# A change to a kernel

A Trainium2 kernel in raw Bass. Each change is traced through the code before it is run; then its result is given, and at the end why.

## The inputs

From the reference program:

~~~python
D_MODEL = 2048
BATCH = 1
SEQ = 256
DEPTH = 2
HEAD_DIM = 128
ATTN_WIDTH = D_MODEL // 2
N_Q_HEADS = ATTN_WIDTH // HEAD_DIM
N_KV_HEADS = max(1, N_Q_HEADS // 4)
GQA_GROUP = N_Q_HEADS // N_KV_HEADS
KV_WIDTH = N_KV_HEADS * HEAD_DIM
WINDOW = 128
BLOCK = 128
GMLP_WIDTH = D_MODEL - ATTN_WIDTH
GMLP_HEAD_DIM = 128
N_GMLP_HEADS = GMLP_WIDTH // GMLP_HEAD_DIM
CHUNK = 128
IN_WIDTH = ATTN_WIDTH + 2 * KV_WIDTH + 2 * GMLP_WIDTH
D_FF = 5632
CONV_WIDTH = 3
ROPE_THETA = 10000.0
EPS = 1e-6
MASK_VALUE = -1e30
DEPTH_2 = 1
CTX_LEN = 256
GRID_W = 64
N_MOD = 6
D_MIX = D_MODEL
HY_W = D_MIX // 2
HY_GROUPS = 8
HY_ORDER = 2
HY_PROJ = (HY_ORDER + 1) * HY_W
HY_CONV = 3
HY_POS_EMB = 33
HY_FILT_H = 64
HY_TARGET = 1e-2
HY_FAST = 0.3
HY_SLOW = 1.5
SSD_W = D_MIX - HY_W
SSD_HEADDIM = 64
SSD_HEADS = SSD_W // SSD_HEADDIM
SSD_GROUPS = 2
SSD_HPG = SSD_HEADS // SSD_GROUPS
SSD_STATE = 128
SSD_CONV = 3
SSD_CHUNK = 128
SSD_XBC = SSD_W + 2 * SSD_GROUPS * SSD_STATE
def setup_inputs(seed=0):
    out = dict(first_inputs(seed))
    for name, value in second_inputs(seed + 1).items():
        if name != "x":
            out[name + "_2"] = value
    return out
def setup_inputs(seed=0):
    import zlib
    import numpy as np
    out = dict(_drawn_inputs(seed))
    spreads = {}
    factors = {'norm1_g': 3.058,
     'q_norm_g': 8.0,
     'k_norm_g': 8.0,
     'sink': 8.0,
     'sgu_ln_g': 8.0,
     'sgu_ln_b': 8.0,
     'b_s': 7.067,
     'attn_out_g': 5.664,
     'sgu_out_g': 5.943,
     'norm2_g': 5.311,
     'conv_b': 8.0,
     'ctx_2': 6.403,
     'c_ctx_2': 8.0,
     'norm1_w_2': 11.172,
     'hy_conv_b_2': 37.171,
     'filt_freq_2': 2.672,
     'hy_norm_w_2': 56.856,
     'ssd_conv_b_2': 64.0,
     'ssd_d_2': 64.0,
     'ssd_norm_w_2': 56.0,
     'norm2_w_2': 11.215}
    for name, (base, spread) in spreads.items():
        noise = np.random.default_rng([zlib.crc32(name.encode()), seed]).standard_normal(out[name].shape)
        drawn = base * np.exp(spread * noise) if base else spread * noise
        out[name] = jnp.asarray(drawn.astype(out[name].dtype))
    for name, factor in factors.items():
        out[name] = (out[name] * factor).astype(out[name].dtype)
    return out
~~~

## The kernel

This version passes the check below. Parts that the changes do not touch are left out, as marked.

~~~python
import math
import numpy as np
D, TOK, TT, P = 2048, 256, 2, 128
KT = D // P
CH = 512
NS = 4
HD, NQ, NKV = 128, 8, 2
DFF = 5632
FT = DFF // P
NPAIR = DFF // CH
EPS = 1e-6
HYW = SSW = 1024
HY_EMB, HY_HID = 33, 64
NH, PH = 16, 64
SEG = 64
DFF2 = 8192
def shape_constants():
# ... lines 18 to 43 left out
    for name, m in (("dft", [np.cos(ang), np.sin(ang)]), ("idft", [np.cos(ang).T / TOK, np.sin(ang).T / TOK])):
        c[name] = np.stack([v.astype(f32).reshape(TT, P, TOK).transpose(1, 0, 2) for v in m], 1).copy()
    return c
def program(nc, t, out):
# ... lines 48 to 60 left out
    def sbt(name, shape, dtype=F32, at=None):
        return sb(name, shape, dtype, at)[0]
# ... lines 63 to 65 left out
        r, at = sb(f"w_raw{s}", [P, 4, CH])
# ... lines 67 to 69 left out
        r, at = sb(f"w_hi{s}", [P, 4, CH], F32R)
# ... lines 71 to 81 left out
    silu_c = sbt("silu_c", [P, 2, KT])
# ... lines 83 to 98 left out
    scale2 = sbt("scale2", [P, 3, KT])
# ... lines 100 to 106 left out
    in_hl, U = sb("in_hl", [P, 2, KT, TOK], F32R)
# ... lines 108 to 176 left out
    at = lambda kb: U + int(kb * 1024)
    in_f = sbt("in_f", [P, KT, TOK], at=at(16))
    hc_h = sbt("hc_h", [P, KT, TOK], F32R, at(64))
    hc_f = sbt("hc_f", [P, KT, TOK], at=at(48))
    hc_l = sbt("hc_l", [P, KT, TOK], F32R, at(48))
# ... lines 182 to 187 left out
    ctx_sb = sbt("ctx_sb", [P, TT, D], at=at(88))
    yB = [sbt(f"yB{i}", [P, TT, CH], at=at(32 + 4 * i)) for i in range(2)]
    cvB = [sbt(f"cvB{i}", [P, 4, TOK], at=at(40 + 4 * i)) for i in range(2)]
    yC = [sbt(f"yC{i}", [P, TT, CH], at=at(32 + 4 * i)) for i in range(2)]
    cvC = [sbt(f"cvC{i}", [P, 4, TOK], at=at(40 + 4 * i)) for i in range(2)]
    hy = [sbt(f"hy{i}", [P, TT, HYW], at=at(64 + 8 * i)) for i in range(3)]
    xs = [sbt(f"xs_{n}", [P, TT, SSW], at=at(88 + 8 * i)) for i, n in enumerate(("x", "ctx"))]
    zg = sbt("zg", [P, TT, SSW], at=at(96))
    states = sbt("states", [P, 2, SSW], at=at(104))
    bcT = sbt("bcT", [P, 4, TOK], at=at(48))
    b_ctx = sbt("b_ctx", [P, TT, TOK], at=at(52))
    dtn = [sbt(f"dt_{n}", [P, 4, 32], at=at(54 + i / 2)) for i, n in enumerate(
        ("raw", "abs", "exp", "w", "w2", "series", "relu", "dt", "da", "cum", "wc"))]
    dt_raw, dt_abs, dt_exp, dt_w, dt_w2, dt_q, dt_relu, dt_v, dt_da, dt_cum, dt_wc = dtn
    dt_T = sbt("dt_T", [32, 2, TOK], at=at(48))
    xw = [sbt(f"xw{i}", [P, TT, SSW], at=at(72 + 8 * i)) for i in range(2)]
# ... lines 204 to 214 stand in the diff
    flt_w = sbt("flt_w", [HY_HID, 2, FC], at=at(106))
    flt_b = [sbt(f"flt_b{i}", [P, FC], at=at((108, 111)[i])) for i in range(2)]
    flt_r = sbt("flt_r", [P, FC], at=at(110))
    Yf = [[sbt(f"Yf{c}{i}", [P, TT, CH], at=at(32 + 8 * c + 4 * i)) for i in range(2)] for c in range(2)]
    Yt = [sbt(f"Yt{i}", [P, TT, CH], at=at(48 + 4 * i)) for i in range(2)]
    hy_sq = sbt("hy_sq", [P, TT, HYW], at=at(0))
    feats = sbt("feats_sb", [HY_EMB, TOK], at=at(104))
    hdn_a, hdn_n = sbt("hdn_a", [HY_HID, TOK], at=at(105)), sbt("hdn_n", [HY_HID, TOK], at=at(106))
    hdn = [sbt("hdn0", [HY_HID, TOK], at=at(107)), sbt("hdn1", [HY_HID, TOK], at=at(109))]
    g_rows = [sbt(f"g_rows{i}", [P, D], at=at(104)) for i in range(2)]
    g_diags = [sbt(f"g_diag{i}", [P, 4, P], at=(at_junk2, at_sum0)[i]) for i in range(2)]
    g_diag = g_diags[0]
    hid_h = sbt("hid_h", [P, KT, TOK], F32R, at(32))
    hid_l = sbt("hid_l", [P, KT, TOK], F32R, at(48))
    n2_f = sbt("n2_f", [P, KT, TOK], at=at(32))
# ... lines 230 to 240 left out
    ps = lambda n: nc.alloc_psum_tensor(n, [P, CH], F32)
    acc = [[ps(f"acc{p}{i}") for i in range(TT)] for p in range(2)]
# ... lines 243 to 248 left out
    w_free = [[sem(f"w_free{s}_{h}") for h in range(2)] for s in range(NS)]
    acc_free = [sem(f"acc_free{p}") for p in range(2)]
# ... lines 251 to 295 left out
    def spread(after, first):
        order = []
        for n in range(11):
            order.append(f"p{n}")
            if n in after:
                order.append(f"a{first + after.index(n)}")
        return order
    def halves(slots, first):
        return {i: (first + k // 2, k % 2) for k, i in enumerate(slots)}
# ... lines 305 to 307 left out
    DN_ADA = [halves(TWO_IN, 24), halves(FOUR_IN, 26), halves(THREE_IN, 30), halves(THREE_IN, 33)]
    DN_TOTAL = {(0, 0): 5, (1, 5): 6, (2, 5): 7, (3, 8): 8}
    DN_KT = [8, 9, 0, 1, 2, 3, 4, 5, 6, 7, 10]
# ... lines 311 to 315 left out
    for l in range(2):
        for stage, orders in (("in", IN_ORDER), ("o", O_ORDER), ("up", None), ("dn", DN_ORDER)):
            if orders is None:
# ... lines 319 to 322 left out
                continue
            for c, order in enumerate(orders):
# ... lines 325 to 366 left out
    def val(engine, v):
        return v if isinstance(v, int) else engine.snap(v)
    def up_iterations(engine, l, pair):
        pair(0, None, UP_AT[l] % NS, UP_AT[l] // NS + 1, l * ADA_LAYER + ADA_SINGLE // 4, 2, None)
        at0 = UP_AT[l] + UP_L
        with engine.Fori(0, (NPAIR - 1) // 2) as jj:
            j = engine.snap(jj * 2 + 1)
            rb = engine.snap(jj * (2 * UP_L // NS) + (at0 // NS + 1))
            i = engine.snap(jj + (l * ADA_LAYER + ADA_UP // 4))
            pair(j, engine.snap(jj * 2), at0 % NS, rb, i, 0, engine.snap(jj + (l * ADA_LAYER + ADA_UP // 4 - 1)))
            pair(engine.snap(jj * 2 + 2), j, at0 % NS + UP_L, rb, i, 2, None)
# ... lines 378 to 389 left out
    DT = 3
    SHARED = 4
    FIRST = [0, 4, 8, 12] + [13 + 5 * c for c in range(8)]
    OUT0 = FIRST[-1] + 5
    OUT = [(0, 2), (0, 3), (1, 2), (1, 3), (0, 0), (0, 1), (1, 0), (1, 1)] + [(c, k) for c in (2, 3) for k in range(4)]
    OUT_FIRST = [min(n for n in range(16) if OUT[n][0] == c) for c in range(4)]
    OUT_LAST = [max(n for n in range(16) if OUT[n][0] == c) for c in range(4)]
    MLP0 = OUT0 + 16
    MLP_ORDER = []
    for n in range(32):
        MLP_ORDER.append(f"p{n}")
        if n % 6 == 2 and n < 24:
            MLP_ORDER.append(f"a{n // 6}")
    MLP_L = len(MLP_ORDER)
    MLP_ADA = {6 * k + 1 + h: (k, h) for k in range(4) for h in range(2)}
    MLP_TOTAL, MLP_MOD, MLP_DIAG, MLP_SPREAD, MLP_ROWS = 22, 23, 24, 25, 26
    assert MLP_L % NS == 0
    def mlp_at(what):
        return MLP0 + MLP_ORDER.index(what)
    def mlp_product(n):
# ... lines 410 to 416 stand in the diff
    def pieces_of(j):
        return [(FIRST[j] + i, q) for i, q in enumerate([0] if j == DT else range(4) if j < SHARED else (0, 1, None, 2, 3))]
    def ring(n, q=0):
        return n % NS, q * (MLP_L // NS) + (R2 + n // NS)
    def numbered(names, first):
        return {n: (i % 2, first + i // 2) for i, n in enumerate(names)}
    HY_CH = range(SHARED, SHARED + 6)
    conv_jobs = [(n, s) for n in range(3) for s in "xc"] + [(n, "x") for n in HY_CH]
    tiles_of = lambda job: 2 if job == (2, "c") else 4
    def back_units(job):
        return 0 if job == (2, "x") else 1 if job == (2, "c") else 2
    FLT_A = [-4, -1, 2, 4, 6, 8, 10, 12]
    FLT_B = [-3, 0, 3, 5, 7, 9, 11, 13]
    order = ["tab", "tab2", "f1", "f2"] + [("ctx", i) for i in range(8)]
    order += [("nm", 0)] + [("x", i) for i in range(6)] + [("nm", 1), ("x", 6), ("x", 7), ("nm", 2)]
    NM_AHEAD = {("F", 0, "c"): 3, ("B", 0, "c"): 4, ("F", 1, "c"): 5, ("B", 1, "c"): 6, ("F", 2, "x"): 7}
    for n in list(range(3)) + list(HY_CH):
        streams = "xc" if n < 3 else "x"
        for way, units in (("F", lambda s: tiles_of((n, s)) // 2), ("B", lambda s: back_units((n, s)))):
            for s in streams:
# ... lines 437 to 447 left out
    for n in range(SHARED):
        uses[0].append(("in", n, "c"))
        uses[1].append(("in", n, "x"))
    for n in range(SHARED, 12):
# ... lines 452 to 455 left out
    for z, pairs in enumerate(Z_PAIRS):
        for m, p in enumerate(pairs):
# ... lines 458 to 461 left out
    USES = {u: (p, counts[p] + i) for p in range(2) for i, u in enumerate(uses[p])}
# ... lines 463 to 470 left out
    SIDE = [{u: k for k, u in enumerate(side_uses[b])} for b in range(2)]
    def z_banks(z, m):
        p = Z_PAIRS[z][m]
        return acc[p] if p < 2 else [tb[UNITS["z", z, i][0]] for i in range(TT)]
    hid_banks = [[*acc[0], *acc[1]], [*tb, *side]]
    sum_banks, SUM_AT = [tb, acc[0], acc[1]], [1, 2, 1, 0]
# ... lines 477 to 483 left out
    def conv_dest(n, s, i):
        if n < 2:
            return xs["xc".index(s)][:, i, n * CH:(n + 1) * CH]
        return hy[(n - SHARED) // 2][:, i, (n % 2) * CH:(n % 2 + 1) * CH]
# ... lines 488 to 500 left out
    def _(sp):
        def piece(src, s, r, n=4):
            for h in range(2):
                ks = slice(2 * h, min(2 * h + 2, n))
                sp.wait_ge(w_free[s][h], r)
# ... lines 506 to 529 left out
        for l in range(2):
            def ada_load(a):
                piece(rows(w_ada2, a % 4 * CH, 4, (l * ADA_LAYER + a // 4) * CH), *place(ADA_AT[l, a]))
            for c, col in enumerate(IN_COLS):
# ... lines 534 to 572 left out
            for c in range(4):
                if (l, c) == (1, 1):
# ... lines 575 to 577 left out
                    for i, name in enumerate(("filt_freq_2", "filt_b1_2", "filt_b2_2")):
# ... lines 579 to 595 left out
        def piece2(n, src):
            s, r = ring(n)
# ... lines 598 to 622 left out
        for j, (col, _, _) in enumerate(CHUNKS):
            if j == DT:
                s, r = ring(FIRST[j])
                for h in range(2):
                    sp.wait_ge(w_free[s][h], r)
                    sp.dma_start(dt_view(raw[s], h), w_in_b[h * D // 2:(h + 1) * D // 2, col:col + 32].rearrange("(k p) n -> p k n", p=P)).then_inc(w_loaded[s][h], 16)
                filter_moves(FIRST[j])
                continue
            for n, s in pieces_of(j):
                if n < 2:
                    continue
# ... lines 634 to 644 left out
        for n in (2, 3):
            for h in range(2):
                sp.wait_ge(w_free[ring(OUT0 + n)[0]][h], ring(OUT0 + n)[1])
        sp.wait_ge(k_stored, 16 * 16)
        for o in range(2):
# ... lines 650 to 652 left out
            if o == 0:
                sp.dma_start(idft[:], t["idft"]).then_inc(idft_in, 16)
# ... lines 655 to 660 left out
        with sp.Fori(0, 4) as q:
            r = sp.snap(q * (MLP_L // NS) + R2)
            for m, what in enumerate(MLP_ORDER):
# ... lines 664 to 704 left out
    def _(act_):
# ... lines 706 to 736 left out
        def x_squares(l, stage, c, junk):
            p, count = ACC[l, stage, c]
            act_.drain()
            act_.wait_ge(acc_free[p], count + 2)
            for i in range(TT):
                square_sum(x_sb[:, i, ds(c * CH, CH)], x_parts[:, i, ds(c, 1)], junk).then_inc(x_sq, 1)
        def whole_hi(names, full, dst, kt0):
            for i, u in enumerate(names):
# ... lines 745 to 751 left out
        def whole_features(names, full, dst):
            for i, u in enumerate(names):
# ... lines 754 to 775 left out
        nc.scalar.activation(silu_c[:].rearrange("p a k -> p (a k)"), tb[0][:, 0:32], ACT.Silu).then_inc(t_free[0], 1)
# ... lines 777 to 782 left out
        for l in range(2):
# ... lines 784 to 800 left out
            for c in range(7):
# ... lines 802 to 848 left out
                sl, r = product_place(l, "in", c, 3)
                act_.wait_ge(w_free[sl][1], r + 1)
                if c == 0:
                    act_.wait_ge(rstd, l * 8 + 1)
                for i in range(TT):
                    src, root = acc[p][i], x_rstd[:, i:i + 1]
                    if c == 0:
                        nc.scalar.activation(qk[:, i, 8:10].rearrange("p h d -> p (h d)"), src[:, 0:256], ACT.Copy, scale=root)
                        nc.scalar.activation(v_sb[:, i], src[:, 256:512], ACT.Copy, scale=root).then_inc(acc_free[p], 1)
                    elif c < 3:
                        nc.scalar.activation(qk[:, i, 4 * c - 4:4 * c].rearrange("p h d -> p (h d)"), src[:], ACT.Copy, scale=root).then_inc(acc_free[p], 1)
                    else:
                        dst = gv if c < 5 else gu
                        o = CH * ((c - 3) % 2)
                        nc.scalar.activation(dst[:, i, o:o + CH], src[:], ACT.Gelu_apprx_tanh, scale=root).then_inc(acc_free[p], 1)
# ... lines 864 to 891 left out
            def gate_values(sl, r):
                act_.wait_ge(w_free[sl][1], r + 1)
                for k in range(TT):
                    nc.scalar.activation(y[1][:, k], acc[l][k][:], ACT.Copy, scale=x_rstd[:, k:k + 1]).then_inc(acc_free[l], 1)
            def up_pair(j, before, off, rb, i, q0, total):
# ... lines 897 to 899 left out
                def product_done(n):
                    sl, r = up_place(off, rb, f"p{n}")
                    act_.wait_ge(w_free[sl][1], r + 1)
# ... lines 903 to 914 left out
                for k in range(TT):
                    nc.scalar.activation(y[0][:, k], acc[1 - l][k][:], ACT.Copy, scale=x_rstd[:, k:k + 1]).then_inc(acc_free[1 - l], 1)
# ... lines 917 to 921 left out
                nc.scalar.activation(cv[0][:], cv[0][:], ACT.Silu).then_inc(silu_s, 1)
# ... lines 923 to 957 left out
        def split_hi2(n, q=0):
            s, r = ring(n, q)
            for h in range(2):
                act_.wait_ge(w_loaded[s][h], r * 16)
                v = (lambda w: dt_view(w, h)) if n == FIRST[DT] else lambda w: w[:, 2 * h:2 * h + 2]
# ... lines 963 to 977 left out
        def back2(n, s):
            for i in range(back_units((n, s))):
                b, k = UNITS["B", n, s, i]
                act_.wait_ge(t_full[b], k)
                if (n, s) == (2, "c"):
                    nc.scalar.activation(b_ctx[:].rearrange("p t n -> p (t n)"), tb[b][:], ACT.Silu).then_inc(t_free[b], 1)
                else:
                    nc.scalar.activation(conv_dest(n, s, i), tb[b][:], ACT.Silu if n < 3 else ACT.Copy).then_inc(t_free[b], 1)
# ... lines 986 to 990 left out
        for j in range(12):
            for n, s in pieces_of(j):
                if n + 2 not in ADA2 and n + 2 >= NS:
                    split_hi2(n + 2)
                if s is None:
                    continue
                if j in (1, 2):
                    (centre2, back2)[s // 2](j - 1, "xc"[s % 2])
                if j > SHARED and j <= SHARED + 6 and s % 2 == 0:
                    (centre2, back2)[s // 2](j - 1, "x")
                if j == SHARED and s < 2:
                    centre2(2, "xc"[s])
                if (j, s) == (SHARED, 1):
# ... lines 1004 to 1006 left out
                    nc.scalar.activation(bcT[:], cvB[0][:], ACT.Silu).then_inc(bc_s, 1)
                if (j, s) == (SHARED, 2):
# ... lines 1009 to 1013 left out
                    for i, m in enumerate((1, 3, 4)):
                        a = nc.scalar.activation(masks_r[:, i], masks[:, m], ACT.Copy)
                    a.then_inc(masks_s, 1)
                if (j, s) == (SHARED, 3):
                    back2(2, "c")
                if (j, s) == (SHARED + 1, 1):
                    act_.wait_ge(side_full[0], SIDE[0]["cum"] + 1)
                    nc.scalar.activation(dt_cum[:].rearrange("p t h -> p (t h)"), side[0][:, 0:P], ACT.Exp).then_inc(side_free[0], 1)
                if j == SHARED + 2 and s % 2 == 1:
                    for g in range(2):
                        act_.wait_ge(side_full[g], SIDE[g]["state", s // 2] + 1)
                        nc.scalar.activation(states[:, s // 2, g * CH:(g + 1) * CH], side[g][:], ACT.Copy).then_inc(side_free[g], 1)
            sl, r = ring(pieces_of(j)[-1][0])
            if j == DT:
                p, _ = USES["in", DT, "c"]
                act_.wait_ge(dt_ctx_s, 1)
                nc.scalar.activation(dt_T[:, 1], acc[p][0][0:32, 0:TOK], ACT.Copy).then_inc(acc_free[p], 1)
                p, _ = USES["in", DT, "x"]
# ... lines 1032 to 1037 stand in the diff
                for i in range(TT):
                    if j >= SHARED + 6:
                        o = (j - SHARED - 6) * CH
                        a = nc.scalar.activation(zg[:, i, o:o + CH], acc[p][i][:], ACT.Silu)
                    else:
                        cols = 256 if (j, st_) == (2, "c") else CH
                        a = nc.scalar.activation(conv_buffers(j, st_)[0][:, i, 0:cols], acc[p][i][:, 0:cols], ACT.Copy)
                a.then_inc(acc_free[p], 1)
        LE, ONES, GE, GT, LT = range(5)
        def low_steps(h, m):
            step = lambda i, d: da_l[:, i, ds(h + d * NH, 1)].bitcast(F32)
            nc.scalar.activation(dll[m][:, 0, 0:2 * P], masks[:, LE:ONES + 1].rearrange("p m q -> p (m q)"), ACT.Copy, scale=step(0, 0))
            nc.scalar.activation(dll[m][:, 0, 2 * P:], masks[:, LE], ACT.Copy, scale=step(1, 0))
            nc.scalar.activation(dll[m][:, 1, 0:2 * P], masks[:, ONES:GE + 1].rearrange("p m q -> p (m q)"), ACT.Copy, scale=step(1, 1))
            nc.scalar.activation(dll[m][:, 1, 2 * P:], masks[:, GE], ACT.Copy, scale=step(0, 1)).then_inc(dll_s, 1)
        def exponentials2(h, m):
            for d in range(2):
                b, k = UNITS["E", 0, d]
                if d == 0:
# ... lines 1057 to 1063 stand in the diff
            low_steps(m, m)
        for h in range(NH):
# ... lines 1066 to 1071 stand in the diff
            a.then_inc(gdiag_s, 1)
        gate_diagonal(0)
        gate_diagonal(1)
        for i in range(4):
            b, k = UNITS["g", i]
            act_.wait_ge(t_full[b], k)
            nc.scalar.activation(g_rows[0][:, i * CH:(i + 1) * CH], tb[b][:], ACT.Copy).then_inc(t_free[b], 1)
            if i < 2:
                gate_diagonal(i + 2)
        act_.wait_ge(gate2_s, 1)
        for i in range(TT):
            for g in range(2):
                square_sum2(xs[0][:, i, g * CH:(g + 1) * CH], ss2[:, 0, 2 * i + g:2 * i + g + 1])
        act_.drain().then_inc(ssd_sq, 1)
        for name, kt0, col in (("ssd", 8, V_SSD), ("hy", 0, V_HY)):
            if name == "hy":
# ... lines 1088 to 1121 left out
        def hidden(q, last):
            kq = q * 4 if last else act_.snap(q * 4)
            for n in range(32):
                if not (last and n >= 30):
                    s, r = ring(mlp_product(n + 2), q)
# ... lines 1127 to 1146 left out
        with act_.Fori(0, 3) as q:
# ... lines 1148 to 1161 left out
    def _(dve):
# ... lines 1163 to 1191 left out
        def add_to_x(l, stage, c, n):
            p, _ = ACC[l, stage, c]
            s, r = product_place(l, stage, 0 if stage == "o" else c, n)
            dve.wait_ge(w_free[s][1], r + 1)
            for i in range(TT):
                at = x_sb[:, i, ds(c * CH, CH)]
                nc.vector.tensor_tensor(at, at, acc[p][i][:], ALU.add).then_inc(acc_free[p], 1)
        nc.vector.memset(cond_rows[:], 0.0).then_inc(first_clear, 1)
        nc.vector.memset(staged[:], 0.0).then_inc(staged_clear, 1)
        for s in range(NS):
            for h in range(2):
                dve.sem_inc(w_free[s][h], 1)
        for s in (*acc_free, *t_free, act_s, ada_mod, gate_rows):
# ... lines 1205 to 1208 left out
        def whole(names, full, low, high, which, shift, kt0, done):
# ... lines 1210 to 1213 left out
            for i, u in enumerate(names):
# ... lines 1215 to 1224 left out
        def block_scales(which):
# ... lines 1226 to 1228 left out
            for m in which:
                kt, c, v = ((16, 0, V_N1), (16, 1, V_N1), (64, 0, V_N2))[m]
                nc.vector.scalar_tensor_tensor(scale2[:, m], mod[:, kt:kt + KT, c], 1.0, table2[:, v:v + KT], ALU.add, ALU.mult)
        def c_sums(dst, src, k0, n):
            for k in range(n):
                c = silu_c[:, 0, k0 + k:k0 + k + 1]
                if k0 + k == 0:
# ... lines 1236 to 1241 left out
        def ada_half(s, r, q, half, vectors):
# ... lines 1243 to 1254 left out
            dve.sem_inc(w_free[s][half], 1)
# ... lines 1256 to 1280 left out
        for l in range(2):
# ... lines 1282 to 1285 left out
            def evicted(c):
                p, count = ACC[l, "in", c]
                dve.wait_ge(acc_free[p], count + 2)
            def head_sums(heads, n, at, scale, bias):
                ss = head_ss[:, at:at + TT * n]
                nc.vector.tensor_tensor(squares[:, :, 0:n], qk[:, :, heads:heads + n], qk[:, :, heads:heads + n], ALU.mult)
                dve.drain()
                nc.vector.tensor_reduce(ss.rearrange("p (t h) -> p t h", t=TT), squares[:, :, 0:n], X_AXIS, ALU.add)
                dve.drain()
                return nc.vector.tensor_scalar(ss, ss, scale, bias, ALU.mult, ALU.add)
# ... lines 1296 to 1361 left out
            for c in range(7):
                for n in range(4):
# ... lines 1364 to 1379 left out
                    if (c, n) == (1, 1):
# ... lines 1381 to 1384 left out
                        head_sums(8, 2, 8, 1.0 / HD, EPS).then_inc(stat, 1)
# ... lines 1386 to 1390 left out
                    if (c, n) == (2, 0):
                        evicted(1)
                        head_sums(0, 4, 0, 1.0, HD * EPS).then_inc(stat, 1)
                    if (c, n) == (2, 1):
                        rope(0, 4, 0).then_inc(roped_s, 1)
                    if (c, n) == (3, 0):
                        evicted(2)
                        head_sums(4, 4, 12, 1.0, HD * EPS).then_inc(stat, 1)
# ... lines 1399 to 1446 left out
            for n in range(16):
# ... lines 1448 to 1457 left out
                if n in (2, 3):
                    k0 = 8 + 4 * (n - 2)
                    gained_lo(l, U_GT + 2 * (n - 2), 4, T_GO + 4 * (n - 2), 16 + k0, lambda kt: mix_low_(k0 + kt), lambda kt: mix_high(k0 + kt))
# ... lines 1461 to 1546 left out
        def split_lo2(n):
            s, r = ring(n)
            for h in range(2):
                dve.wait_ge(w_hi[s][h], r)
                v = (lambda w: dt_view(w, h)) if n == FIRST[DT] else lambda w: w[:, 2 * h:2 * h + 2]
# ... lines 1552 to 1616 left out
        def by_head(x):
            return x.rearrange("p t (h w) -> p t h w", w=PH)
        def per_head(x):
            return x.unsqueeze(3).to_broadcast([P, TT, NH, PH])
# ... lines 1621 to 1642 left out
        def filter_spectrum(s):
# ... lines 1644 to 1649 left out
            for m, dst in enumerate((flt_q, flt_h0)):
# ... lines 1651 to 1678 left out
        for j in range(12):
            for n, s in pieces_of(j):
                if n > 0:
                    filter_first(n)
                if n + 2 in ADA2:
                    i, q = ADA2[n + 2]
                    sl, r = ring(n + 2)
                    for h in range(2):
                        dve.wait_ge(w_loaded[sl][h], r * 16)
                        c_sums(ada_last[i - ADA_BLOCK], raw[sl][:, 2 * h:2 * h + 2], 4 * q + 2 * h, 2).then_inc(w_hi[sl][h], 1)
                        dve.drain().then_inc(w_lo[sl][h], 1)
                        dve.sem_inc(w_free[sl][h], 1)
                elif n + 2 >= NS:
                    split_lo2(n + 2)
                if (j, s) == (SHARED, 1):
# ... lines 1694 to 1696 left out
                if s is None:
                    continue
                if (j, s) == (SHARED + 4, 3):
# ... lines 1700 to 1702 left out
                if j == DT:
                    sl, r = ring(FIRST[DT])
                    dve.wait_ge(w_free[sl][1], r + 1)
                if j == SHARED and s < 2:
                    taps2(2, "xc"[s])
                if (j, s) == (SHARED, 3):
                    step_logs()
                if SHARED < j <= SHARED + 6 and s == 0:
                    taps2(j - 1, "x")
                if (j, s) == (SHARED + 1, 3):
# ... lines 1713 to 1717 left out
                if (j, s) == (11, 1):
# ... lines 1719 to 1722 left out
                    nc.vector.tensor_tensor(by_head(xs[0]), by_head(xs[0]),
                                            d_res[:].unsqueeze(1).to_broadcast([P, TT, NH]).unsqueeze(3).to_broadcast([P, TT, NH, PH]), ALU.mult)
        LE, ONES, GE, GT, LT = range(5)
        def masked_scores(g):
            dve.wait_ge(side_full[g], SIDE[g]["CB"] + 1)
            for d, blocks in enumerate((((0, 0, LE), (0, 1, None), (1, 1, LE)), ((1, 0, None), (1, 1, GE), (0, 0, GE)))):
                for n, (si, li, m) in enumerate(blocks):
                    o = cbm[:, g, d, n * P:(n + 1) * P]
                    src = side[g][:, si * TOK + li * P:si * TOK + (li + 1) * P]
                    if m is None:
                        a = nc.vector.tensor_copy(o, src)
                    else:
                        a = nc.vector.tensor_tensor(o, src, masks[:, m], ALU.mult)
            a.then_inc(side_free[g], 1)
        def head_steps(h, m):
            step = lambda i, d: da_h[:, i, ds(h + d * NH, 1)].bitcast(F32)
            nc.vector.tensor_scalar(dlh[m][:, 0, 0:2 * P], masks[:, LE:ONES + 1].rearrange("p m q -> p (m q)"), step(0, 0), None, ALU.mult)
            nc.vector.tensor_scalar(dlh[m][:, 0, 2 * P:], masks[:, LE], step(1, 0), None, ALU.mult)
            nc.vector.tensor_scalar(dlh[m][:, 1, 0:2 * P], masks[:, ONES:GE + 1].rearrange("p m q -> p (m q)"), step(1, 1), None, ALU.mult)
            nc.vector.tensor_scalar(dlh[m][:, 1, 2 * P:], masks[:, GE], step(0, 1), None, ALU.mult).then_inc(dlh_s, 1)
        def head_products(h, g, m):
            for d in range(2):
# ... lines 1745 to 1751 stand in the diff
        head_steps(1, 1)
        for g in range(2):
            masked_scores(g)
            dve.drain()
            with dve.Fori(0, 4 - g) as hp:
                for m in range(2):
                    head_products(dve.snap(hp * 2 + (8 * g + m)), g, m)
                    head_steps(dve.snap(hp * 2 + (8 * g + m + 2)), m)
        for m in range(2):
            head_products(NH - 2 + m, 1, m)
        block_scales((2,))
        for g in range(2):
            for i in range(TT):
                ch = slice(g * CH, (g + 1) * CH)
                for d in range(2):
                    dve.wait_ge(side_full[d], SIDE[d]["off", g, i] + 1)
                    nc.vector.tensor_tensor(off_t[d][:].rearrange("p (h w) -> p h w", w=PH), side[d][:].rearrange("p (h w) -> p h w", w=PH),
                                            dt_cum[:, i, d * NH + 8 * g:d * NH + 8 * g + 8].unsqueeze(2).to_broadcast([P, 8, PH]), ALU.mult).then_inc(side_free[d], 1)
# ... lines 1770 to 1774 left out
                a = nc.vector.tensor_tensor(xs[0][:, i, ch], xs[0][:, i, ch], acc[g][i][:], ALU.add)
            a.then_inc(acc_free[g], 1)
        dve.drain()
        nc.vector.tensor_tensor(xs[0][:], xs[0][:], zg[:], ALU.mult).then_inc(gate2_s, 1)
        def spectra(z):
            o, c = z // 2, z % 2
            ch = slice(c * CH, (c + 1) * CH)
            for m in range(2):
# ... lines 1783 to 1793 left out
                if Z_PAIRS[z][m] < 2:
                    a.then_inc(acc_free[Z_PAIRS[z][m]], 1)
# ... lines 1796 to 1850 left out
        for n in range(16):
            if n >= 2:
                split_lo2(OUT0 + n + 2)
            if n in OUT_LAST:
                sl, r = ring(OUT0 + n)
                dve.wait_ge(w_free[sl][1], r + 1)
                c = OUT_LAST.index(n)
                gated_add(0, c % 2, c, acc[c % 2], acc_free[c % 2])
# ... lines 1859 to 1875 left out
        def hidden(q, last):
            hq = 8 * q if last else dve.snap(q * 8)
            for n in range(32):
                if not (last and n >= 30):
                    s, r = ring(mlp_product(n + 2), q)
# ... lines 1881 to 1891 left out
                if n % NS == 3:
                    c, p = n // NS % 4, n // NS % 2
                    sl, r = ring(mlp_product(n), q)
                    if not (last and n == 31):
                        dve.wait_ge(w_free[sl][1], r + 1)
                    if n >= 16:
# ... lines 1898 to 1900 left out
                        elif last:
                            continue
# ... lines 1903 to 1917 left out
                if n in MLP_ADA:
                    k, h = MLP_ADA[n]
                    ada_half(*ring(mlp_at(f"a{k}"), q), k, h, 1)
# ... lines 1921 to 1940 left out
        with dve.Fori(0, 3) as q:
# ... lines 1942 to 1957 left out
    def _(pe):
        def product(p, s, r, high, low, k0, first, final):
            for k in range(4):
                kt = k0 + k
                if k % 2 == 0:
                    pe.wait_ge(w_lo[s][k // 2], r)
                for i in range(TT):
                    tok = slice(i * P, (i + 1) * P)
                    nc.tensor.matmul(acc[p][i][:], high(kt)[:, tok], hi[s][:, k], start=(kt == first), stop=False)
                    nc.tensor.matmul(acc[p][i][:], high(kt)[:, tok], lo[s][:, k], start=False, stop=False)
                    last = nc.tensor.matmul(acc[p][i][:], low(kt)[:, tok], hi[s][:, k], start=False, stop=(kt == final))
                if k % 2 == 1:
                    last.then_inc(w_free[s][k // 2], 1)
# ... lines 1971 to 1978 left out
        def turn(l, u, blocks):
            b, k = unit(l, u)
            pe.wait_ge(t_free[b], k)
            for i, src in enumerate(blocks):
# ... lines 1983 to 1991 left out
        def turn2(u, blocks, to=None):
            b = fill(u)
            for i, src in enumerate(blocks):
# ... lines 1995 to 2019 left out
        for l in range(2):
# ... lines 2021 to 2055 left out
            def take_acc(stage, c):
                p, count = ACC[l, stage, c]
                pe.wait_ge(acc_free[p], count)
                return p
            def added(stage, c):
                p, count = ACC[l, stage, c]
                pe.wait_ge(acc_free[p], count + 2)
# ... lines 2063 to 2068 left out
            for c in range(7):
                p = take_acc("in", c)
                for s in range(NS):
                    if c == 0:
                        chunk_ready(l, U_N1, s)
                    product(p, *product_place(l, "in", c, s), n1_high, n1_low, 4 * s, 0, KT - 1)
# ... lines 2075 to 2077 left out
                    if (l, c, s) == (1, 0, 0):
                        pq, count = ACC[0, "dn", 3]
                        pe.wait_ge(acc_free[pq], count + 2)
# ... lines 2081 to 2120 left out
            for n, (c, k) in enumerate(O_SEQ):
# ... lines 2122 to 2127 left out
                product(ACC[l, "o", c][0], *product_place(l, "o", 0, n), mix_high, mix_low_, 4 * k, 0, KT - 1)
# ... lines 2129 to 2138 left out
            def turn_chunk(j, c):
                pe.wait_ge(acc_free[(vp, gp)[c]], j * 2 + ((v_reads, g_reads)[c] + 2))
# ... lines 2141 to 2147 left out
            def up_pair(j, before, off, rb, i, q0, total):
                def up_product(n):
                    product((vp, gp)[n // 4], *up_place(off, rb, f"p{n}"), n2_high, n2_low, 4 * (n % 4), 0, KT - 1)
                pe.wait_ge(acc_free[vp], j * 2 + v_reads)
# ... lines 2152 to 2163 left out
                pe.wait_ge(acc_free[gp], j * 2 + g_reads)
# ... lines 2165 to 2169 left out
            for c in range(4):
                p = take_acc("dn", c)
                for i in range(DN):
# ... lines 2173 to 2175 left out
                    first, final = (4 * DN_KT[0], 4 * DN_KT[-1] + 3) if c == 0 else (0, FT - 1)
                    product(p, *product_place(l, "dn", c, i), lambda kt: ah[:, kt], lambda kt: al[:, kt], 4 * k, first, final)
# ... lines 2178 to 2187 left out
                        added("dn", c - 1)
                        turn_x(1, U_N1, c - 1)
                    if (l, c) == (1, 2) and i in (3, 6):
                        b = fill(f"f{i // 3}")
                        if i == 3:
                            pe.wait_ge(filt_in, 16 * 7)
                            last = nc.tensor.matmul(tb[b][0:HY_HID, 0:TOK], fw1[:], feats[:], start=True, stop=True)
                        else:
                            pe.wait_ge(sin_s, 1)
                            last = nc.tensor.matmul(tb[b][0:HY_HID, 0:TOK], fw2[:], hdn[0][:], start=True, stop=True)
                        last.then_inc(t_full[b], 1)
                    if (c, i) in DN_TOTAL:
                        total = l * ADA_LAYER + DN_TOTAL[c, i]
                        ada_total(total, total < ADA_BOTH)
                    if l == 1 and c == 3 and 6 <= i <= 9:
# ... lines 2203 to 2211 stand in the diff
                    for k in range(2):
                        kt = k0 + 2 * h + k
                        for i in range(TT):
                            tok = slice(i * P, (i + 1) * P)
                            o = banks[i][:, 0:cols]
                            nc.tensor.matmul(o, h_[:, kt, tok], wh[:, k, 0:cols], start=(kt == first), stop=False)
                            nc.tensor.matmul(o, h_[:, kt, tok], wl[:, k, 0:cols], start=False, stop=False)
                            last = nc.tensor.matmul(o, l_[:, kt, tok], wh[:, k, 0:cols], start=False, stop=(kt == final))
                if frees:
                    last.then_inc(w_free[s][h], 1)
        def product_features(n, k0, banks, q):
            s, r = ring(n, q)
            for k in range(4):
                kt, h = k0 + k, k // 2
                if k % 2 == 0:
                    pe.wait_ge(w_lo[s][h], r)
                for f in range(4):
# ... lines 2229 to 2231 left out
                    if kt < KT - 1:
# ... lines 2233 to 2237 left out
                if k % 2 == 1:
                    last.then_inc(w_free[s][h], 1)
        def product_dt(n, streams):
            s, r = ring(n)
            for h in range(2):
                pe.wait_ge(w_lo[s][h], r)
                wh, wl = dt_view(hi[s], h), dt_view(lo[s], h)
                for banks, h_, l_, done in streams:
                    o = banks[0][0:32, 0:TOK]
                    for k in range(KT // 2):
                        kt = KT // 2 * h + k
                        nc.tensor.matmul(o, wh[:, k], h_[:, kt], start=(kt == 0), stop=False)
                        nc.tensor.matmul(o, wl[:, k], h_[:, kt], start=False, stop=False)
                        last = nc.tensor.matmul(o, wh[:, k], l_[:, kt], start=False, stop=(kt == KT - 1))
                    if done is not None and h == 1:
                        last.then_inc(done, 1)
                last.then_inc(w_free[s][h], 1)
        def turn_dt():
            for s in "xc":
                read(("in", DT, s))
# ... lines 2258 to 2263 left out
        def take(use):
            p, k = USES[use]
            pe.wait_ge(acc_free[p], k)
            return p
        def read(use):
            p, k = USES[use]
            pe.wait_ge(acc_free[p], k + 1)
# ... lines 2271 to 2317 left out
        def last_total(i):
            sl, r = ring(max(n for n in ADA2 if ADA2[n][0] == i))
            o = fill_side(0, ("ada", i))
            pe.wait_ge(w_free[sl][1], r + 1)
# ... lines 2322 to 2324 left out
        def filter_visit(slot):
# ... lines 2326 to 2335 left out
            if slot in FLT_B:
# ... lines 2337 to 2342 left out
                for m, src in enumerate((flt_sum, flt_dif)):
# ... lines 2344 to 2348 left out
        for j in range(12):
            cols = CHUNKS[j][2]
            streams = [(acc[take(("in", j, "x"))], in_h, in_l, 32 if j == DT else CH)]
            if j < SHARED:
                streams.append((acc[take(("in", j, "c"))], hc_h, hc_l, cols))
            if j == 0:
                for n, s in pieces_of(j):
                    pe.wait_ge(part2_lo, 2 * s + 2)
                    product2(n, 4 * s, streams[1:], frees=False)
                    filter_visit(s - 4)
                    if s > 0:
                        turn_x2(2 * s - 2)
                        turn_x2(2 * s - 1)
            for n, s in pieces_of(j):
                if s is None:
                    continue
                if j == 0:
                    pe.wait_ge(part2_lo, 8 + 2 * s + 2)
                if j == DT:
# ... lines 2368 to 2373 stand in the diff
                    turn_dt()
                if (j, s) == (0, 0):
                    turn_x2(6)
                    turn_x2(7)
                if (j, s) == (SHARED + 4, 1):
                    last_total(ADA_BLOCK)
                if j in (1, 2):
                    (forward, backward)[s // 2](j - 1, "xc"[s % 2])
                if j == SHARED and s < 2:
                    forward(2, "xc"[s])
                if (j, s) == (SHARED, 3):
                    backward(2, "c")
                if SHARED < j <= SHARED + 6 and s % 2 == 0:
                    (forward, backward)[s // 2](j - 1, "x")
                if (j, s) == (SHARED + 1, 1):
                    running_sums()
                if j == SHARED + 2 and s % 2 == 1:
# ... lines 2391 to 2398 left out
        def head_sums(h, m):
            pe.wait_ge(dlh_s, h + 1)
            pe.wait_ge(dll_s, h + 1)
            for d in range(2):
                b, k = UNITS["E", 0, d]
                pe.wait_ge(t_free[b], h + k)
                across = (P, 0)[d]
                for w in (dlh[m], dll[m]):
                    nc.tensor.matmul(tb[b][:, 0:3 * P], masks_r[:, 1 + d], w[:, d], start=(w is dlh[m]), stop=False)
                for w in (dlh[m], dll[m]):
                    last = nc.tensor.matmul(tb[b][:, across:across + P], masks_r[:, 0], w[:, d, 2 * P:], start=False, stop=(w is dll[m]))
                last.then_inc(t_full[b], 1)
        def head_outputs(h, g, m, at_):
            pe.wait_ge(mt_s, h + 1)
            blk = lambda d, n: decays[m][:, d, n * P:(n + 1) * P]
            val = lambda d, i: xdt[d][:, i, ds(at_ + g * CH, PH)]
            for i, terms in enumerate((((0, 0, 0), (1, 0, 1), (1, 2, 0)), ((0, 1, 0), (0, 2, 1), (1, 1, 1)))):
                for n, (d, blk_n, src) in enumerate(terms):
# ... lines 2417 to 2430 stand in the diff
                head_outputs(NH - 1, g, 1, 7 * PH)
            nc.tensor.sem_inc(y_done, 1)
        for g in range(2):
            for i in range(TT):
                for d in range(2):
                    o = fill_side(d, ("off", g, i))
                    nc.tensor.matmul(o[:], bcT[:, 2 + g, i * P:(i + 1) * P], states[:, d, g * CH:(g + 1) * CH], start=True, stop=True).then_inc(side_full[d], 1)
        def spread_gate(i):
            b = fill(("g", i))
            pe.wait_ge(gdiag_s, i + 1)
            for f in range(4):
                last = nc.tensor.matmul(tb[b][:, f * P:(f + 1) * P], masks[:, ONES], g_diags[i % 2][:, f], start=True, stop=True)
            last.then_inc(t_full[b], 1)
        def transform(z, m):
            o, c = z // 2, z % 2
            if m == 0 and o > 0:
# ... lines 2447 to 2459 left out
        def inverse(z):
            o, c = z // 2, z % 2
            pe.wait_ge(yf_s, z + 1)
            for i in range(TT):
                o_ = fill_side(i, ("conv", o, c))
                for m in range(2):
                    for ft in range(TT):
                        last = nc.tensor.matmul(o_[:], idft[:, m, ft, i * P:(i + 1) * P], Yf[c][m][:, ft], start=(m + ft == 0), stop=(m + ft == 2))
# ... lines 2468 to 2493 left out
        for n, (c, k) in enumerate(OUT):
# ... lines 2495 to 2502 left out
            product2(OUT0 + n, 4 * k, [(acc[c % 2], in_h, in_l, CH)], 0, 4 * OUT[OUT_FIRST[c]][1], 4 * OUT[OUT_LAST[c]][1] + 3)
# ... lines 2504 to 2513 left out
        def last_rows(banks):
            for i in range(TT):
                tok = slice(i * P, (i + 1) * P)
                for n in (30, 31):
                    s, r = ring(mlp_product(n), 3)
                    for k in range(4):
# ... lines 2520 to 2524 left out
                        last = nc.tensor.matmul(banks[i][:], hid_l[:, kt, tok], hi[s][:, k], start=False, stop=(kt == KT - 1))
                last.then_inc(rows_done, 1)
        def hidden(q, last_q):
            hq = 8 * q if last_q else pe.snap(q * 8)
            def twice(k):
                return 2 * q + k if last_q else pe.snap(q * 2 + k)
# ... lines 2531 to 2543 left out
            for c in range(4):
# ... lines 2545 to 2548 left out
                for s in range(NS):
# ... lines 2550 to 2552 left out
                    if last_q and n >= 30:
                        if n == 30:
                            last_rows(sum_banks[SUM_AT[c]])
                        continue
                    product2(mlp_product(n), 4 * s, [(sum_banks[SUM_AT[c]], hid_h, hid_l, CH)], q)
# ... lines 2558 to 2568 left out
        for p in range(2):
            pe.wait_ge(acc_free[p], MLP_A[p])
        for u in (6, 7):
            emptied(("n2", u))
        with pe.Fori(0, 3) as q:
# ... lines 2574 to 2590 left out
~~~

## The check

Each version is built for the chip and then run in the instruction-level simulator with its race detector on. The run must end, and the outputs must be finite and agree with the reference within bounds. A version can fail by a data race, a semaphore race, a deadlock, NaN or inf, wrong values, a read of memory that it has not written, or a refusal by the build. The simulator fills memory that was never written with NaN and refuses most reads of bytes that still belong to an earlier tile.

## Change 1, to the kernel above

~~~diff
--- before.py
+++ after.py
@@ -204,11 +204,11 @@
     xdt = [sbt(f"xdt{i}", [P, TT, SSW], at=at(32 + 8 * i)) for i in range(2)]
     off_t = [sbt(f"off_t{i}", [P, CH], at=at(60 + 2 * i)) for i in range(2)]
     dlh = [sbt(f"dlh{i}", [P, 2, 3 * P], F32R, at(3 * i)) for i in range(2)]
-    dll = [sbt(f"dll{i}", [P, 2, 3 * P], F32R, at(24 + 3 * i)) for i in range(2)]
+    dll = [sbt(f"dll{i}", [P, 2, 3 * P], F32R, at(22 + 3 * i)) for i in range(2)]
     da_h, da_l = (sbt(n, [P, 4, 32], F32R, at(54 + i / 2)) for i, n in enumerate(("da_h", "da_l")))
     masks_r = sbt("masks_r", [P, 3, P], F32R, at_sum0)
     decays = [sbt(f"decays{i}", [P, 2, 3 * P], at=at(6 + 3 * i)) for i in range(2)]
-    cbm = sbt("cbm", [P, 2, 2, 3 * P], at=at(12))
+    cbm = sbt("cbm", [P, 2, 2, 3 * P], at=at(16))
     FC = 256
     flt_h0, flt_q, flt_sum, flt_dif = (sbt(n, [P, TT, FC], at=at(80 + 2 * i)) for i, n in enumerate(("flt_h0", "flt_q", "flt_sum", "flt_dif")))
     flt_decay = sbt("flt_decay", [P, TT, FC], at=at(104))
@@ -410,7 +410,7 @@
         return mlp_at(f"p{n}") if n < 32 else MLP_L + mlp_at(f"p{n - 32}")
     s_hyb, s_fw = (OUT0 + 2) % NS, (OUT0 + 3) % NS
     K = [[sbt(f"K{o}{i}", [P, TT, HYW], at=(at_raw, at_hi)[i][(s_hyb, s_fw)[o]]) for i in range(2)] for o in range(2)]
-    idft = sbt("idft_sb", [P, 2, TT, TOK], at=at(18))
+    idft = sbt("idft_sb", [P, 2, TT, TOK], at=at(12))
     k_store = nc.dram_tensor("k_store", (8, P, 2, TT, FC), F32, kind="Internal").ap()
     R2 = RING1 // NS + 1
     ADA2 = {FIRST[j] + 2: (ADA_BLOCK + (j - SHARED) // 4, (j - SHARED) % 4) for j in range(SHARED, 12)}
@@ -1032,6 +1032,8 @@
                 act_.wait_ge(w_free[sl][1], r + 1)
                 nc.scalar.activation(dt_T[:, 0], acc[p][0][0:32, 0:TOK], ACT.Copy).then_inc(acc_free[p], 1)
                 continue
+            if j == 11:
+                continue
             act_.wait_ge(w_free[sl][1], r + 1)
             for st_ in ("xc" if j < SHARED else "x"):
                 p, k = USES["in", j, st_]
@@ -1057,7 +1059,14 @@
                     act_.wait_ge(mt_used, h + 1)
                 act_.wait_ge(t_full[b], h + k)
                 nc.scalar.activation(decays[m][:, d], tb[b][:, 0:3 * P], ACT.Exp).then_inc(t_free[b], 1)
-        sl, r = ring(pieces_of(11)[-1][0])
+        def last_gate():
+            sl, r = ring(pieces_of(11)[-1][0])
+            act_.wait_ge(w_free[sl][1], r + 1)
+            p, k = USES["in", 11, "x"]
+            for i in range(TT):
+                a = nc.scalar.activation(zg[:, i, CH:], acc[p][i][:], ACT.Silu)
+            a.then_inc(acc_free[p], 1)
+        sl, r = ring(pieces_of(11)[-2][0])
         act_.wait_ge(w_free[sl][1], r + 1)
         act_.wait_ge(da_split, 1)
         for m in range(2):
@@ -1066,6 +1075,8 @@
             exponentials2(h, h % 2)
             if h + 2 < NH:
                 low_steps(h + 2, h % 2)
+            if h == 3:
+                last_gate()
         def gate_diagonal(i):
             for f in range(4):
                 a = nc.scalar.activation(g_diags[i % 2][:, f], ident[:], ACT.Copy, scale=mod[:, 32 + 4 * i + f, 0:1])
@@ -1745,7 +1756,7 @@
                 b, k = UNITS["E", 0, d]
                 dve.wait_ge(t_free[b], h + (k + 1))
             nc.vector.tensor_tensor(decays[m][:], decays[m][:], cbm[:, g], ALU.mult).then_inc(mt_s, 1)
-        sl, r = ring(pieces_of(11)[-1][0])
+        sl, r = ring(pieces_of(11)[-2][0])
         dve.wait_ge(w_free[sl][1], r + 1)
         head_steps(0, 0)
         last_modulation(ADA_BLOCK + 1)
@@ -2203,9 +2214,9 @@
                         pe.wait_ge(ctx_n, 2)
                         for u in (2 * (i - 6), 2 * (i - 6) + 1):
                             turn2(("ctx", u), [ctx_sb[:, j, kt * P:(kt + 1) * P] for kt in (2 * u, 2 * u + 1) for j in range(TT)])
-        def product2(n, k0, streams, q=0, first=0, final=KT - 1, frees=True):
+        def product2(n, k0, streams, q=0, first=0, final=KT - 1, frees=True, halves=(0, 1)):
             s, r = ring(n, q)
-            for h in range(2):
+            for h in halves:
                 pe.wait_ge(w_lo[s][h], r)
                 wh, wl = hi[s][:, 2 * h:2 * h + 2], lo[s][:, 2 * h:2 * h + 2]
                 for banks, h_, l_, cols in streams:
@@ -2368,6 +2379,8 @@
                     product_dt(n, [(*streams[1][0:3], dt_ctx_s), (*streams[0][0:3], None)])
                     filter_visit(n)
                     continue
+                if (j, s) == (11, 3):
+                    continue
                 product2(n, 4 * s, streams[0:1] if j == 0 else streams)
                 filter_visit(n)
                 if (j, s) == (SHARED, 0):
@@ -2417,14 +2430,23 @@
                     last = nc.tensor.matmul(acc[g][i][:, ds(at_, PH)], blk(d, blk_n), val(d, src), start=(n == 0), stop=(n == 2))
             last.then_inc(mt_used, 1)
         pe.wait_ge(masks_s, 1)
+        z_piece, z_s = pieces_of(11)[-1]
         head_sums(0, 0)
+        product2(z_piece, 4 * z_s, streams, halves=(0,))
+        head_sums(1, 1)
+        product2(z_piece, 4 * z_s, streams, halves=(1,))
         for g in range(2):
             take(("y", g))
-            with pe.Fori(0, 4 - g) as hp:
-                head_sums(pe.snap(hp * 2 + (8 * g + 1)), 1)
-                head_outputs(pe.snap(hp * 2 + 8 * g), g, 0, pe.snap(hp * (2 * PH)))
-                head_sums(pe.snap(hp * 2 + (8 * g + 2)), 0)
-                head_outputs(pe.snap(hp * 2 + (8 * g + 1)), g, 1, pe.snap(hp * (2 * PH) + PH))
+            if g == 0:
+                head_outputs(0, 0, 0, 0)
+                head_sums(2, 0)
+                head_outputs(1, 0, 1, PH)
+            with pe.Fori(0, 3) as hp:
+                n0 = (2, 8)[g]
+                head_sums(pe.snap(hp * 2 + (n0 + 1)), 1)
+                head_outputs(pe.snap(hp * 2 + n0), g, 0, pe.snap(hp * (2 * PH) + n0 % 8 * PH))
+                head_sums(pe.snap(hp * 2 + (n0 + 2)), 0)
+                head_outputs(pe.snap(hp * 2 + (n0 + 1)), g, 1, pe.snap(hp * (2 * PH) + (n0 % 8 + 1) * PH))
             if g == 1:
                 head_sums(NH - 1, 1)
                 head_outputs(NH - 2, g, 0, 6 * PH)
~~~

### Trace

1. The diff, hunk by hunk.
- `dll` moves from 24/27 to 22/25 KiB and `cbm` from 12 to 16 KiB past U.
- `idft` moves from 18 to 12 KiB past U.
- ACT skips the eviction of chunk 11 in the chunk loop.
- ACT gains `last_gate`, called at h == 3, and its entry wait goes from piece `[-1]` to `[-2]`.
- DVE's entry wait moves the same way.
- `product2` gains `halves`.
- PE skips (11, 3) in the chunk loop, runs it in halves around `head_sums(0, 0)` and `head_sums(1, 1)`, and peels heads 0 and 1 off the g = 0 loop.

2. Byte map. `in_hl` is [P, 2, 16, 256] fp32: high parts at 0–16 KiB, low parts at 16–32, one KiB per kt. The delayed piece has s = 3, so kt 12..15. It reads 12–16 and 28–32. New occupants:
- `dlh` 0–3 and 3–6, `decays` 6–9 and 9–12
- `cbm` (2·2·384·4 = 6 KiB) 16–22
- `dll` 22–25 and 25–28
- `idft` (2·2·256·4 = 4 KiB) 12–16

Only `idft` touches live bytes. The others do not overlap each other.

3. Do the early writes wait for the older readers? FIRST[11] = 13 + 35 = 48, and `pieces_of(11)` is (48,0), (49,1), (50,None), (51,2), (52,3). `[-2]` is n = 51, slot 3. `w_free[3][1]` at r + 1 comes from the last matmul with kt 11. The Trainium skill's TensorE page says matmuls start and complete in program order, so kt 0..11 are all read by then. `dlh`, `dll`, `decays` and `cbm` lie over kt 0..11 only. The new entry wait covers them.

4. Can the `idft` DMA land before piece 52 is read? SP waits `w_free[ring(OUT0 + n)[0]][h]` for n = 2, 3. OUT0 = 53, so these are pieces 55 (slot 3) and 56 (slot 0). The ring value of 56 is that of 52 plus one, so SP waits for both halves of 52. The same wait covers K in the raw and hi slots. The load is ordered behind the reads.

5. What writes 12–16 after the load? The OUT products read `in_h`, beginning with (0,2), so kt 8..11. The ACT loop goes `("ssd", 8, V_SSD)` then `("hy", 0, V_HY)`. The SSD half of `in_h` is therefore 8–16 KiB, and the new `idft` lies inside it. The old 18–22 lay in the low parts of the other half. `inverse(z)` reads `idft` for all four z. If the SSD turns precede the last inverse, their eviction overwrites `idft`. The ACT lines (1088 to 1121) and the PE order (2468 to 2493) are left out, so this stays open.

6. Product in halves. `halves=(0,)` does kt 12, 13 and `halves=(1,)` does 14, 15. Since `first` is 0, no start flag clears the bank; stop falls at kt 15. `streams` still holds j = 11's single entry. Each half increments its own `w_free[0][h]` once, as before. `w_lo` for 52 comes from `split_lo2(52)`, run by DVE at n = 50. Between the halves `head_sums(1, 1)` writes tb banks, not acc, so the partial sum is undisturbed.

7. PE's skip also drops whatever followed product2 for (11, 3). `filter_visit(52)` is skipped; FLT_A and FLT_B end at 12 and 13, so the printed lists give it no work. Lines 2391 to 2398 are left out; a call keyed to (11, 3) there, such as the last ada total, would be lost. That cannot be shown.

8. Head order by hand.
- Peel: sums 0, sums 1, outputs 0, sums 2, outputs 1.
- g = 0, n0 = 2: hp = 0 gives sums 3, out 2, sums 4, out 3; hp = 1 gives 5, 4, 6, 5; hp = 2 gives 7, 6, 8, 7. Columns are hp·128 + 128 and + 192, ending at 384 and 448.
- g = 1, n0 = 8: sums 9, out 8, sums 10, out 9; the last trip gives sums 13, out 12, sums 14, out 13. Columns start at 0.
- Tail: sums 15, outputs 14 and 15.

All sixteen heads appear once, with m equal to the parity.

9. Does PE's new order block? `head_sums(1, 1)` needs `dlh_s` 2, which DVE gives from `head_steps(1, 1)` without awaiting any product. `dll_s` 2 comes from `low_steps(1, 1)` before the head loop. `head_outputs(0)` needs `mt_s` 1, after ACT's exponentials of head 0. `head_sums(2, 0)` needs `head_steps(2)`, which follows `head_products(0)`. No cycle.

10. `last_gate` and the acc pair. Evicting at h == 3 needs sums 3 from PE, which comes after `take(("y", 0))`. If chunk 11 used pair 0, that take would wait on `last_gate`, a deadlock. The assignment (lines 452 to 455) is left out. Shared chunks end with x on pair 1, so plain alternation from chunk 4 on pair 0 puts 11 on pair 1. Then `take(("y", 0))` needs only chunk 10, evicted in the loop, and `take(("y", 1))` comes after head 7, past ACT's h == 3.

11. `zg` is read by `nc.vector.tensor_tensor(xs[0][:], xs[0][:], zg[:], ...)`. PE starts y for g = 1 only after `last_gate` frees pair 1, and DVE adds that y before the gate. Its columns, `zg[:, i, CH:]`, are the old ones for chunk 11 (o = 512). The values are complete.

12. Weighing. Ranges, waits, head order and the delayed eviction close on printed lines. Three places rest on omitted lines: the SSD eviction against `idft` (the most serious, a race if the turns come early), chunk 11's pair, and work keyed to (11, 3). The riskiest new access whose ordering is printed is the `idft` load over kt 12..15, closed by `sp.wait_ge(w_free[ring(OUT0 + n)[0]][h], ring(OUT0 + n)[1])`. The forecast is a pass, with a data race on `idft` as the main alternative.

Verdict before the run: it passes the check (chance of passing: 57 in 100).

### Result

The version failed with a data race.

~~~text
RaceCondition: Single-core race (core 0)
READ(idft_sb_251) without proper synchronization with prior op WRITE(in_hl_104) which is Activation instruction #1659, but this READ is only synchronized with Activation instructions through #1658.
Prior Instruction I-5339 : ACT Activation wait:S[t_full0]>=160 out=[dt.float32r@in_hl_104_set+3072:[[8192, 128], [1, 256]]] in=[dt.float32@turn0_set:[[512, 128], [1, 256]], 0, dt.float32@table2_92_set+44:[[192, 128], [1, 1]], 0] func=ActivationFunctionType.Copy 
Current Instruction I-20149 :  PE Matmult wait:S[side_free0]>=27 out=[dt.float32@side0_set:[[512, 128], [1, 512]]] in=[dt.float32@Yf10_214_set:[[1024, 128], [1, 512]], dt.float32@idft_sb_251_set:[[1024, 128], [1, 128]]] start_tensor_calc=True stop_tensor_calc=False tile_size=(128, 128) tile_position=(0, 0) 
~~~

## Trying a fix

Step 5 named this fault: the ACT write at `in_hl` element 3072 is byte 12 KiB, `idft`'s start, and the PE read of `idft_sb` is an inverse. `idft` needs 18–22 KiB again; `cbm` must return to 12–18, its writes behind piece 52's reads of kt 12..15.

~~~diff
--- before.py
+++ after.py
@@ -209,5 +209,5 @@
     masks_r = sbt("masks_r", [P, 3, P], F32R, at_sum0)
     decays = [sbt(f"decays{i}", [P, 2, 3 * P], at=at(6 + 3 * i)) for i in range(2)]
-    cbm = sbt("cbm", [P, 2, 2, 3 * P], at=at(16))
+    cbm = sbt("cbm", [P, 2, 2, 3 * P], at=at(12))
     FC = 256
     flt_h0, flt_q, flt_sum, flt_dif = (sbt(n, [P, TT, FC], at=at(80 + 2 * i)) for i, n in enumerate(("flt_h0", "flt_q", "flt_sum", "flt_dif")))
@@ -411,5 +411,5 @@
     s_hyb, s_fw = (OUT0 + 2) % NS, (OUT0 + 3) % NS
     K = [[sbt(f"K{o}{i}", [P, TT, HYW], at=(at_raw, at_hi)[i][(s_hyb, s_fw)[o]]) for i in range(2)] for o in range(2)]
-    idft = sbt("idft_sb", [P, 2, TT, TOK], at=at(12))
+    idft = sbt("idft_sb", [P, 2, TT, TOK], at=at(18))
     k_store = nc.dram_tensor("k_store", (8, P, 2, TT, FC), F32, kind="Internal").ap()
     R2 = RING1 // NS + 1
@@ -1762,4 +1762,6 @@
         last_modulation(ADA_BLOCK + 1)
         head_steps(1, 1)
+        sl, r = ring(pieces_of(11)[-1][0])
+        dve.wait_ge(w_free[sl][1], r + 1)
         for g in range(2):
             masked_scores(g)
~~~

The map becomes `dlh` 0–6, `decays` 6–12, `cbm` 12–18, `idft` 18–22, `dll` 22–28, without overlap; `idft` leaves the SSD ranges 8–16 and 24–32. The new DVE wait follows `head_steps(1, 1)`, so both halves of piece 52 can finish without `mt_s`, and no cycle arises. The low-part reads at 28–32 stay untouched. What remains is a later fault that the first one hid, or a left-out tenant; a pass is likely. Chance of passing: 88 in 100.

The patched version passed the check.

The run confirms the layout and shows that the new DVE wait does not deadlock; it was not run on a chip. The patch cures the fault. The masked scores give up their overlap with piece 52. "`cbm` must return to 12–18" is too strong: with `idft` at 16–20 and `dll` at 20–26, `cbm` could take 26–32 behind the same wait, by the printed map; that layout was not run, and tenants in left-out lines are not excluded. No hunk was tested alone.

## Why change 1 failed

Bytes lent inside `in_hl` are safe only from the last read of the old values to the first write of the new ones. The message shows that the inverse's read of `idft` is not ordered with ACT's write to high kt 12; the PE order itself is left out. ACT's order `("ssd", 8, V_SSD)` before `("hy", 0, V_HY)` tells the old place from the new one: before the change, `at(18)` was low kt 2..5, in the half that is filled later.

A chip could be harmed: the Trainium skill's architecture page calls unsynchronised access between engines a real hazard, and in the order of the message the inverse would read `in_hl` values in place of `idft` (not run).

The trace in hindsight. Step 5 found the place: "If the SSD turns precede the last inverse, their eviction overwrites `idft`." It then left the matter open, and step 12 still forecast a pass. It looked for the omitted issue order instead of comparing lifetimes. The printed code points to them: ACT takes "ssd" before "hy", and the hy half needs the convolution results, which `inverse` makes from `idft`. The bytes would be safe only if the SSD writes to kt 12..15 waited for the last inverse, and no printed line makes them wait.

Step 4 tested only the older readers of those bytes, and step 12 then called that the riskiest ordering closed. The new writer was the danger. Recounted, the byte ranges of step 2 and the head order of step 8 hold, and the patched version keeps that head order.

To carry over. When a buffer moves onto bytes of another tensor, check the next writer of those bytes as well as their last reader. Here the old place lay in the half that is written after the last `idft` read, and the new one in the half that is written first.
